# A change to a kernel

A Trainium2 kernel in raw Bass. Each change is traced through the code before it is run; then its result is given, and at the end why.

## The inputs

From the reference program:

~~~python
D_MODEL = 1024
BATCH = 1
SEQ = 512
DEPTH = 2
CHUNK = 64
Q_BLOCK = 128
N_MIXERS = 2
N_CONV_LAYERS = (DEPTH + 1) // 2
N_ATTN_LAYERS = DEPTH // 2
CONV_WIDTH = 31
N_HEADS = 8
HEAD_DIM = D_MODEL // N_HEADS // 2
V_DIM = 2 * HEAD_DIM
N_GROUPS = 4
EXPERTS_PER_GROUP = 8
N_EXPERTS = N_GROUPS * EXPERTS_PER_GROUP
TOP_K = 2
D_EXPERT = D_MODEL // 2
ROW_BLOCK = 256
EPS = 1e-6
kernel_name = "hybrid_conv_diffattn_hmoe"
_drawn_inputs = setup_inputs
def setup_inputs(seed: int = 0) -> dict:
    key = jax.random.key(seed)
    ks = iter(jax.random.split(key, 32))
    f32 = jnp.float32
    def nrm(shape, scale):
        return jax.random.normal(next(ks), shape, f32) * scale
    def gain(shape):
        return 1.0 + nrm(shape, 0.02)
    D, NC, NA = D_MODEL, N_CONV_LAYERS, N_ATTN_LAYERS
    return {
        "x": nrm((BATCH, SEQ, D), 1.0),
        "norm1_g": gain((DEPTH, D)),
        "norm2_g": gain((DEPTH, D)),
        "conv_w_in": nrm((NC, D, 2 * D), D ** -0.5),
        "conv_b_in": nrm((NC, 2 * D), 0.02),
        "conv_dw": nrm((NC, CONV_WIDTH, D), CONV_WIDTH ** -0.5),
        "conv_dw_b": nrm((NC, D), 0.02),
        "conv_ln_g": gain((NC, D)),
        "conv_ln_b": nrm((NC, D), 0.02),
        "conv_w_out": nrm((NC, D, D), D ** -0.5),
        "conv_b_out": nrm((NC, D), 0.02),
        "attn_w_qkv": nrm((NA, D, 3 * D), D ** -0.5),
        "attn_q_g": gain((NA, HEAD_DIM)),
        "attn_k_g": gain((NA, HEAD_DIM)),
        "attn_lq1": nrm((NA, HEAD_DIM), 0.1),
        "attn_lk1": nrm((NA, HEAD_DIM), 0.1),
        "attn_lq2": nrm((NA, HEAD_DIM), 0.1),
        "attn_lk2": nrm((NA, HEAD_DIM), 0.1),
        "attn_subln_g": gain((NA, V_DIM)),
        "attn_w_o": nrm((NA, D, D), D ** -0.5),
        "moe_w_grp": nrm((DEPTH, D, N_GROUPS), D ** -0.5),
        "moe_b_grp": nrm((DEPTH, N_GROUPS), 0.01),
        "moe_w_exp": nrm((DEPTH, D, N_EXPERTS), D ** -0.5),
        "moe_b_exp": nrm((DEPTH, N_EXPERTS), 0.01),
        "moe_w1": nrm((DEPTH, N_EXPERTS, D, D_EXPERT), D ** -0.5),
        "moe_w3": nrm((DEPTH, N_EXPERTS, D, D_EXPERT), D ** -0.5),
        "moe_w2": nrm((DEPTH, N_EXPERTS, D_EXPERT, D), D_EXPERT ** -0.5),
    }
def setup_inputs(seed=0):
    import zlib
    import numpy as np
    out = dict(_drawn_inputs(seed))
    spreads = {}
    factors = {'attn_q_g': 4.045,
     'attn_k_g': 3.078,
     'attn_lq1': 5.234,
     'attn_subln_g': 2.832,
     'moe_b_grp': 8.0,
     'moe_b_exp': 3.95}
    for name, (base, spread) in spreads.items():
        noise = np.random.default_rng([zlib.crc32(name.encode()), seed]).standard_normal(out[name].shape)
        drawn = base * np.exp(spread * noise) if base else spread * noise
        out[name] = __import__('jax').numpy.asarray(drawn.astype(out[name].dtype))
    for name, factor in factors.items():
        out[name] = (out[name] * factor).astype(out[name].dtype)
    return out
~~~

## The kernel

This version passes the check below. Parts that the changes do not touch are left out, as marked.

~~~python
import math
from contextlib import ExitStack
import concourse.bass as bass
from concourse import mybir
F32 = mybir.dt.float32
F16 = mybir.dt.float16
BF16 = mybir.dt.bfloat16
I32 = mybir.dt.int32
ALU = mybir.AluOpType
ACT = mybir.ActivationFunctionType
AX = mybir.AxisListType
P = 128
D = 1024
T = 512
NT = T // P
NC = D // P
EPS = 1e-6
# ... lines 18 to 23 stand in the diff
GROUPS = 4
PER_GROUP = 8
EXPERTS = GROUPS * PER_GROUP
D_EXPERT = 512
ROUTES = GROUPS + EXPERTS
SLOTS = 64
ASSIGN = 2 * T
# ... lines 31 to 34 left out
UNIT = 4096
BIG = 3.0e38
FAR = 2048
LAYERS = 2
MIX_UNITS = (6, 8)
MOE_UNITS = 3 * EXPERTS - 4
FIRST = (0, MIX_UNITS[0] + MOE_UNITS)
ROUTE_LOADS = 16 * (12 + 4 * LAYERS)
LAMBDA_INIT = 0.8 - 0.6 * math.exp(-0.3 * 1)
def trunk(nc, x, norm1_g, norm2_g, conv_w_in, conv_b_in, conv_dw, conv_dw_b, conv_ln_g, conv_ln_b,
# ... lines 45 to 48 left out
    def sb(name, shape, dt=F32):
        return ctx.enter_context(nc.sbuf_tensor(name, shape, dt))
    def sem(name):
        return ctx.enter_context(nc.semaphore(name))
    with ctx:
        x_res = sb("x_res", [P, NT, D])
        hT = sb("hT", [P, NC, T])
        ring = sb("ring", [P, RING, UNIT])
        area1 = sb("area1", [P, UNIT])
        area2 = sb("area2", [P, UNIT])
        area3 = sb("area3", [P, UNIT])
        scratch = sb("scratch", [P, 5632])
        ident = sb("ident", [P, P])
        ones = sb("ones", [P, P])
        halves = sb("halves", [P, P])
        iota_slot = sb("iota_slot", [P, P])
# ... lines 65 to 68 left out
        token2 = sb("token2", [P, 2, NT])
        assign2 = sb("assign2", [P, 2, NT])
        far_in = sb("far_in", [P, 1])
# ... lines 72 to 80 left out
        chan = sb("chan", [P, NC, TAPS + 5])
# ... lines 82 to 85 left out
        gates = sb("gates", [P, 2, NT])
        gain_sb = sb("gain_sb", [P, LAYERS, NC])
# ... lines 88 to 94 stand in the diff
        bank = [banks2[i // 2][:, i % 2, :] for i in range(8)]
        xn_dram = [nc.dram_tensor(f"xn_dram{l}", [2 * T, D // 2], F32, kind="Internal").ap() for l in range(LAYERS)]
        y_dram = [nc.dram_tensor(f"y_dram{l}", [2 * ASSIGN, D // 2], F32, kind="Internal").ap() for l in range(LAYERS)]
# ... lines 98 to 108 left out
        ssq_done, std_done, xn_done = sem("ssq_done"), sem("std_done"), sem("xn_done")
        rstd_done = sem("rstd_done")
        xt_ready, xt_taken = sem("xt_ready"), sem("xt_taken")
        x_done = sem("x_done")
# ... lines 113 to 118 stand in the diff
        xn_stored, logits_ready, exp_in, exp_done = sem("xn_stored"), sem("logits_ready"), sem("exp_in"), sem("exp_done")
# ... lines 120 to 126 stand in the diff
        v_ready, v_done = sem("v_ready"), sem("v_done")
        s_ready, m_done, p_done, a_done = sem("s_ready"), sem("m_done"), sem("p_done"), sem("a_done")
        aT_ready, aT_done, o_ready, o_done, o_sq = sem("aT_ready"), sem("aT_done"), sem("o_ready"), sem("o_done"), sem("o_sq")
        on_std, on_done, oT_ready, oT_done = sem("on_std"), sem("on_done"), sem("oT_ready"), sem("oT_done")
        lam_sum, lam_exp = sem("lam_sum"), sem("lam_exp")
        names = ("xT_ready", "xT_taken", "up_ready", "silu_done", "h_done", "hid_ready", "hid_taken", "y_ready", "y_taken")
        main = [{n: sem(f"{n}_main{l}") for n in names} for l in range(LAYERS)]
        over = [{n: sem(f"{n}_over{l}") for n in names} for l in range(LAYERS)]
        xe_loaded = [[sem(f"xe_loaded{l}_{s}") for s in range(2)] for l in range(LAYERS)]
        y_stored = [[sem(f"y_stored{l}_{s}") for s in range(2)] for l in range(LAYERS)]
# ... lines 137 to 140 left out
        at_copied = [sem(f"at_copied{l}") for l in range(LAYERS)]
# ... lines 142 to 146 left out
        def alone(eng):
            eng.sem_inc(waits_alone, 1)
# ... lines 149 to 157 left out
        def w_chunks(n):
            return unit(n).rearrange("p (c n) -> p c n", c=NC)
        xn = area1[:].rearrange("p (t f) -> p t f", t=NT)
        sq_ct = area1[:].rearrange("p (c t) -> p c t", c=NC)
        uT = area2[:].rearrange("p (c t) -> p c t", c=NC)
        chan_rows = area3[0:TAPS + 5, 0:D]
        b_wide = area2[:, 0:D]
        PAD = TAPS - 1
        u_buf = [scratch[:, b * (T + PAD):(b + 1) * (T + PAD)] for b in range(2)]
        base = 2 * (T + PAD)
        sg = [scratch[:, base + b * T:base + (b + 1) * T] for b in range(2)]
# ... lines 169 to 187 stand in the diff
        tmp2 = scratch[:, 1024:1280]
        pick = [r2(512 + 128 * k, 128).rearrange("p (t e) -> p t e", t=NT) for k in range(2)]
        both = r2(768, 64).bitcast(F16).rearrange("p (t e) -> p t e", t=NT)
# ... lines 191 to 202 left out
        hot_slot = scratch[:, 2048:2048 + NT * P].bitcast(F16).rearrange("p (k s) -> p k s", k=2 * NT)
# ... lines 204 to 237 left out
        def mix_bank(l, k):
            return bank[k % 4 + 2 * l]
# ... lines 240 to 246 left out
        N_MOE = (1, 3)
        @block.sync
        def _(sp):
# ... lines 250 to 253 left out
            def moe_weights(l, freed, meanwhile):
# ... lines 255 to 258 left out
                def w1_of(e):
                    return w1v[e]
                def w3_of(e):
                    return w3v[e]
                def w2_of(e):
                    return w2v[e]
                def to_ring(r, src, *free):
                    n = n0 + r
                    sp.wait_ge(*free)
                    load_unit(unit(n), src, unit_loaded[n % RING])
                def to_extra(k, src, *free):
                    sp.wait_ge(*free)
                    load_unit(extra_units[k], src, extra_loaded[k])
                up, y = main[l]["up_ready"], main[l]["y_ready"]
                to_ring(0, w1_of(0), *freed[0])
                to_ring(1, w3_of(0), *freed[1])
                to_ring(2, w1_of(1), *freed[2])
                to_ring(3, w3_of(1), *freed[3])
# ... lines 277 to 296 stand in the diff
                n_over = sp.value_load(ctl[0:1, 0:1], min_val=0, max_val=OVER)
                def over_tile(j, freed=None):
                    e = sp.value_load(ctl[0:1, bass.ds(j + 1, 1)], min_val=0, max_val=EXPERTS - 1)
                    for k, w in enumerate((w1_of(e), w3_of(e), w2_of(e))):
                        if freed:
# ... lines 302 to 308 stand in the diff
                        sp.wait_ge(over[l]["y_ready"], j)
                        alone(sp)
                        over_tile(j)
            w_in, w_out = conv_w_in[0], conv_w_out[0]
            for t in range(NT):
                sp.dma_start(x_res[:, t, :], x[0, t * P:(t + 1) * P, :]).then_inc(x_loaded[t], 16)
# ... lines 315 to 345 left out
            done = main[0]
            def qkv_unit(n):
                mix_unit(n0 + n, cols_dram(w_qkv, qkv_cols[n]))
# ... lines 349 to 357 stand in the diff
            sp.wait_ge(moe_over, 1)
            for t in range(NT):
                sp.wait_ge(y_loaded[t], 16)
# ... lines 361 to 372 left out
        def _(pool):
            g = nc.gpsimd
            linked = [0]
            def link(ins):
                linked[0] += 1
                ins.then_inc(pool_chain, 1)
                pool.wait_ge(pool_chain, linked[0])
# ... lines 380 to 407 left out
            for t in range(NT):
# ... lines 409 to 415 stand in the diff
                    if w > 1:
                        pool.wait_ge(tap_added, k - 1)
                    g.tensor_tensor(pacc[ct % 2], pacc[ct % 2], tap[(k - 1) % TAP_BUFS], ALU.add).then_inc(tap_added, 1)
            def moe_rows(l):
                m, o = main[l], over[l]
                def gather(s, e, wait_at):
                    g.tensor_copy(at_in[:, s:s + 1], rows_in[:, bass.ds(e, 1)]).then_inc(at_copied[l], 1)
                    pool.wait_ge(at_copied[l], wait_at)
                    alone(pool)
# ... lines 425 to 430 stand in the diff
                    g.tensor_copy(at_out[:, s:s + 1], rows_out[:, bass.ds(e, 1)]).then_inc(at_copied[l], 1)
                    pool.wait_ge(at_copied[l], wait_at)
                    alone(pool)
                    g.indirect_dma_start(out=y_dram[l][:, :],
                                         out_offset=bass.IndirectOffsetOnAxis(ap=at_out[:, s:s + 1], axis=0),
                                         in_=y_sb[s], in_offset=None,
                                         bounds_check=2 * ASSIGN - 1, oob_is_err=False).then_inc(y_stored[l][s], 16)
# ... lines 438 to 454 stand in the diff
                        scatter(s, i * 2 + s, i * 4 + (2 * s + 3))
                next_rows(EXPERTS - 1, 1, 2 * EXPERTS - 6)
                scatter(0, EXPERTS - 4, 2 * EXPERTS - 5)
                def over_gather(j):
                    g.tensor_copy(at_in[:, 0:1], rows_in[:, bass.ds(j + EXPERTS, 1)]).then_inc(at_copied_over[l], 1)
# ... lines 460 to 464 left out
                def over_scatter(j):
# ... lines 466 to 469 left out
                    g.indirect_dma_start(out=y_dram[l][:, :],
                                         out_offset=bass.IndirectOffsetOnAxis(ap=at_out[:, 0:1], axis=0),
                                         in_=y_sb[0], in_offset=None,
                                         bounds_check=2 * ASSIGN - 1, oob_is_err=False).then_inc(over_y[l], 16)
# ... lines 474 to 476 left out
                with pool.If(n_over > 0):
# ... lines 478 to 484 stand in the diff
                with pool.If(n_over > 1):
                    with pool.Fori(1, n_over) as j:
# ... lines 487 to 492 left out
        def _(act):
            a = nc.scalar
            linked = [0]
            def link(ins):
                linked[0] += 1
                ins.then_inc(act_chain, 1)
                act.wait_ge(act_chain, linked[0])
# ... lines 500 to 516 left out
            def squares(ct):
                act.wait_ge(conv_done, ct + 1)
                a.activation(sq_ct[:, ct, :], uT[:, ct, :], ACT.Square).then_inc(sq_done, 1)
            act.wait_ge(chan_taken, 1)
            def gate(ct):
# ... lines 522 to 529 stand in the diff
                for w in range(POOL_TAPS):
                    k = ct * (POOL_TAPS - 1) + w - 1
                    dst = pacc[ct % 2] if w == 0 else tap[k % TAP_BUFS]
# ... lines 533 to 543 stand in the diff
                act.wait_ge(ln_x, ct + 1)
                a.activation(uT[:, ct, :], uT[:, ct, :], ACT.Silu, bias=chan[:, ct, TAPS + 2:TAPS + 3],
                             scale=chan[:, ct, TAPS + 1:TAPS + 2]).then_inc(ln_done, 1)
# ... lines 547 to 558 left out
            def silu_of(sems, s, e1):
                act.wait_ge(sems["up_ready"], e1)
                a.activation(s_sb[s][SLOTS:P, :], bank[2 + s][0:SLOTS, :], ACT.Silu).then_inc(sems["silu_done"], 1)
            def take_y(sems, s, e1):
                act.wait_ge(sems["y_ready"], e1)
                a.activation(y_sb[s], bank[6 + s][:], ACT.Copy).then_inc(sems["y_taken"], 1)
            def experts(l):
                m = main[l]
                def step(e, s, first=False):
                    silu_of(m, s, e + 1)
                    if not first:
                        act.wait_ge(y_stored[l][1 - s], e * 8 - (16 - 8 * s))
                    take_y(m, 1 - s, e)
# ... lines 572 to 583 stand in the diff
                    act.wait_ge(y_stored[l][0], 16 * (EXPERTS // 2))
                    with act.Fori(0, n_over) as j:
                        silu_of(over[l], 0, j + 1)
                        take_y(over[l], 0, j + 1)
                for s in range(2):
                    act.wait_ge(y_stored[l][s], 16 * (EXPERTS // 2))
                act.wait_ge(moe_over, l + 1)
                for t in range(NT):
                    act.dma_start(y_in[t], y_dram[l][4 * t * P:4 * (t + 1) * P, :].rearrange("(p r) f -> p (r f)", r=4)
                                  ).then_inc(y_loaded[t], 16)
            route(0)
            act.wait_ge(lists_done, 1)
            experts(0)
            for t in range(NT):
                norm_stats(N_PRE[1], t)
                normalise(N_PRE[1], t)
# ... lines 600 to 634 left out
            for h, g, e in attention_steps():
# ... lines 636 to 655 left out
                if e is not None:
                    act.wait_ge(o_sq, NT * (e + 1))
                    cols = slice(NT * e, NT * (e + 1))
                    a.activation(o_std[:, cols], o_ssq[:, cols], ACT.Sqrt, bias=eps[:], scale=1.0 / P).then_inc(on_std, 1)
                if h is not None:
                    act.wait_ge(q_ss, h + 1)
                    a.activation(q_std, q_ss_bank, ACT.Sqrt, bias=eps[:], scale=1.0 / HEAD_DIM).then_inc(q_root, 1)
                    act.wait_ge(k_ss, h + 1)
                    a.activation(k_std, k_ss_bank[:], ACT.Sqrt, bias=eps[:], scale=1.0 / HEAD_DIM).then_inc(k_root, 1)
            route(1)
            act.wait_ge(lists_done, 2)
            experts(1)
        @block.vector
        def _(dve):
            v = nc.vector
            linked = [0]
            def link(ins):
                linked[0] += 1
                ins.then_inc(dve_chain, 1)
                dve.wait_ge(dve_chain, linked[0])
# ... lines 676 to 696 left out
            def gated(ct):
                ub = u_buf[ct % 2]
                dve.wait_ge(gate_done, ct + 1)
                if ct >= 2:
                    dve.wait_ge(tap_made, (ct - 1) * POOL_TAPS)
                v.scalar_tensor_tensor(ub[:, PAD:PAD + T], bank[2 * (ct % 2)][:], chan[:, ct, TAPS + 3:TAPS + 4], sg[ct % 2],
                                       ALU.add, ALU.mult).then_inc(u_done, 1)
            gated(0)
            for ct in range(NC):
# ... lines 706 to 712 stand in the diff
                        dve.wait_ge(bias_added, NT)
                    if k >= 2:
                        dve.wait_ge(dve_taps, k0 + k - 1)
                    elif ct >= 1:
                        dve.wait_ge(conv_done, ct)
                    if k < 2:
                        ins = v.tensor_scalar(acc, ub[:, w:w + T], chan[:, ct, w:w + 1],
                                              chan[:, ct, TAPS:TAPS + 1] if k == 0 else 0.0, ALU.mult, ALU.add)
# ... lines 721 to 744 stand in the diff
                for n in range(2):
                    for t in range(NT):
                        k = NT * n + t
                        dve.wait_ge(mix_ready, 8 * l + k + 1)
# ... lines 749 to 758 left out
            bt = lambda ap, k: ap.unsqueeze(2).to_broadcast([P, ap.shape[1], k])
# ... lines 760 to 766 stand in the diff
                one = lambda ap: ap[:, t:t + 1]
# ... lines 768 to 785 left out
                v.tensor_tensor(both[:, t, :], pick[0][:, t, :], pick[1][:, t, :], ALU.add).then_inc(picks_done, 1)
            def slots(l, lo, hi):
# ... lines 788 to 807 stand in the diff
                cmp_e = cmp.rearrange("p (e s) -> p e s", s=STEPS)
                link(v.tensor_tensor(cmp_e, bt(count, STEPS), steps[:].unsqueeze(1).to_broadcast([P, EXPERTS, STEPS]), ALU.is_gt))
# ... lines 810 to 823 left out
                link(v.tensor_tensor(v8(5), v8(5), v8(0), ALU.add))
# ... lines 825 to 835 stand in the diff
                link(v.tensor_reduce(over_e[0:1, 1:OVER + 1], oc, AX.X, ALU.add))
                link(v.tensor_copy(over_e[0:1, 0:1], tiles_inc[0:1, EXPERTS - 1:EXPERTS]))
                v.tensor_scalar(ctl[:], over_e[0:1, :], float(EXPERTS), None, ALU.min).then_inc(ctl_done, 1)
                dve.wait_ge(lists2_ready, l + 1)
                v.tensor_scalar(rows_out[:], bank[6][:, 0:TILES], far_out[:], None, ALU.add).then_inc(lists2_done, 1)
# ... lines 841 to 847 left out
            def take_xT(l, sems, s, e1):
                n = N_MOE[l]
                dve.wait_ge(sems["xT_ready"], e1)
                v.tensor_tensor(xeT[s].rearrange("p j h k -> p (j h) k"),
                                bank[s][:].rearrange("p (c k) -> p c k", k=SLOTS),
                                gain_jh[n], ALU.mult).then_inc(sems["xT_taken"], 1)
# ... lines 854 to 864 left out
            def experts(l):
                m = main[l]
                def step(e, s):
# ... lines 868 to 874 stand in the diff
                        step(i * 2 + (1 + q), 1 - q)
# ... lines 876 to 980 left out
        def _(pe):
# ... lines 982 to 996 left out
            def stay_warm(n, dst):
                for _ in range(n):
                    mm(dst[:], ident[:], x_res[:, 0, 0:512], start=True, stop=True)
# ... lines 1000 to 1004 left out
            for t in range(NT):
# ... lines 1006 to 1013 stand in the diff
                for ct in range(NC):
# ... lines 1015 to 1017 left out
            for ct in range(NC):
# ... lines 1019 to 1029 left out
                if ct == 3:
                    pe.wait_ge(chan_taken, 1)
# ... lines 1032 to 1043 stand in the diff
                        if n == 1:
# ... lines 1045 to 1056 stand in the diff
                transpose_xn(N_MOE[l], NT - 1)
            def logits(l, t):
# ... lines 1059 to 1067 left out
            def route(l):
# ... lines 1069 to 1071 left out
                pe.wait_ge(picks_done, NT * l + end)
                for t in range(end):
# ... lines 1074 to 1094 stand in the diff
                last.then_inc(lists_ready, 1)
            def lists2(l):
# ... lines 1097 to 1103 left out
                last.then_inc(sems["xT_ready"], 1)
            def up(sems, s, w1, w3, e1):
                pe.wait_ge(sems["xT_taken"], e1)
# ... lines 1107 to 1114 left out
            def hid_T(sems, s, e1):
                pe.wait_ge(sems["h_done"], e1)
                alone(pe)
                for j in range(4):
                    last = nc.tensor.transpose(bank[4 + s][:, j * SLOTS:(j + 1) * SLOTS], h_sb[s][:, j:j + 509:4],
                                               ident[0:SLOTS, 0:SLOTS])
                last.then_inc(sems["hid_ready"], 1)
# ... lines 1122 to 1129 left out
            def experts(l):
                m = main[l]
                n0 = FIRST[l] + MIX_UNITS[l]
                def in_ring(r, i=0):
                    n = n0 + r
                    return unit(n), unit_loaded[n % RING], i * 16 + 16 * (n // RING + 1)
                def in_extra(k):
                    return extra_units[k], extra_loaded[k], 16 * (l + 1)
                def up_step(e, s, w1, w3):
                    pe.wait_ge(w1[1], w1[2])
# ... lines 1140 to 1146 stand in the diff
                    if not first:
                        pe.wait_ge(m["y_taken"], e - 1)
# ... lines 1149 to 1163 stand in the diff
                step(4, 0, in_ring(7), in_ring(8), in_ring(9))
                step(5, 1, in_ring(10), in_ring(11), in_ring(12))
                with pe.Fori(0, EXPERTS // 2 - 4) as i:
# ... lines 1167 to 1175 stand in the diff
                pe.wait_ge(ctl_done, l + 1)
# ... lines 1177 to 1350 left out
~~~

## The check

Each version is built for the chip and then run in the instruction-level simulator with its race detector on. The run must end, and the outputs must be finite and agree with the reference within bounds. A version can fail by a data race, a semaphore race, a deadlock, NaN or inf, wrong values, a read of memory that it has not written, or a refusal by the build. The simulator fills memory that was never written with NaN and refuses most reads of bytes that still belong to an earlier tile.

## Change 1, to the kernel above

~~~diff
--- before.py
+++ after.py
@@ -18,6 +18,8 @@
 TAPS = 31
 TAP_BUFS = 3
 POOL_TAPS = 12
+PE_TAPS = 21
+ROWS = 32
 HEADS = 8
 HEAD_DIM = 64
 CHUNK = 64
@@ -88,7 +90,6 @@
         ctl = sb("ctl", [1, 1 + OVER], I32)
         rows_in = sb("rows_in", [P, TILES], I32)
         rows_out = sb("rows_out", [P, TILES], I32)
-        rows_first = sb("rows_first", [P, 2], I32)
         at_in = sb("at_in", [P, 2], I32)
         at_out = sb("at_out", [P, 2], I32)
         banks2 = [ctx.enter_context(nc.psum_tensor(f"banks{2 * i}_{2 * i + 1}", [P, 2, 512], F32)) for i in range(4)]
@@ -113,6 +114,7 @@
         chan_ready, chan_taken = sem("chan_ready"), sem("chan_taken")
         glu_ready, gate_done, u_done = sem("glu_ready"), sem("gate_done"), sem("u_done")
         tap_made, tap_added, conv_done, sq_done = sem("tap_made"), sem("tap_added"), sem("conv_done"), sem("sq_done")
+        diag_done, pe_taps_done, ln_rs, ln_wide = sem("diag_done"), sem("pe_taps_done"), sem("ln_rs"), sem("ln_wide")
         stats_ready, ln_var, ln_std, ln_x, ln_done = sem("stats_ready"), sem("ln_var"), sem("ln_std"), sem("ln_x"), sem("ln_done")
         bias_loaded, bias_added = sem("bias_loaded"), sem("bias_added")
         mix_ready, mix_taken = sem("mix_ready"), sem("mix_taken")
@@ -120,7 +122,7 @@
         picks_done, ranks_ready, hot_done, lists_ready, lists_done = (
             sem("picks_done"), sem("ranks_ready"), sem("hot_done"), sem("lists_ready"), sem("lists_done"))
         lists2_ready, lists2_done, ctl_done = sem("lists2_ready"), sem("lists2_done"), sem("ctl_done")
-        slots_done, first_ready, first_done = sem("slots_done"), sem("first_ready"), sem("first_done")
+        hot_first_done = sem("hot_first_done")
         qk_ready, qk_sq, q_ss, k_ss, q_copied, q_root, k_root, q_rs_done, k_done = (
             sem("qk_ready"), sem("qk_sq"), sem("q_ss"), sem("k_ss"), sem("q_copied"), sem("q_root"), sem("k_root"),
             sem("q_rs_done"), sem("k_done"))
@@ -169,19 +171,22 @@
         tap = [scratch[:, base + (2 + b) * T:base + (3 + b) * T] for b in range(TAP_BUFS)]
         pacc = [scratch[:, base + (5 + b) * T:base + (6 + b) * T] for b in range(2)]
         sums = (bank[6], bank[7])
-        ln_mu = area3[:, 1024:1024 + T]
-        ln_r = area3[:, 1024 + T:1024 + 2 * T]
-        ln_t = area3[:, 1024 + 2 * T:1024 + 3 * T]
+        diag = [area3[:, w * P:(w + 1) * P] for w in range(PE_TAPS)]
+        ln_mu, ln_r, ln_t = (area3[:, (PE_TAPS + k) * P:(PE_TAPS + k + 1) * P] for k in range(3))
+        mu_wide, r_wide = bank[6], bank[7]
         xe = [scratch[:, s * 512:(s + 1) * 512] for s in range(2)]
         xeT = [scratch[:, 1024 + s * 512:1536 + s * 512].rearrange("p (j h k) -> p j h k", j=4, h=2) for s in range(2)]
         s_sb = [scratch[:, 2048 + s * 512:2560 + s * 512] for s in range(2)]
         h_sb = [scratch[0:SLOTS, 3072 + s * 512:3584 + s * 512] for s in range(2)]
         hidT = [scratch[:, 4096 + s * 256:4352 + s * 256].rearrange("p (j k) -> p j k", j=4) for s in range(2)]
         y_sb = [scratch[:, 4608 + s * 512:5120 + s * 512] for s in range(2)]
-        extra_units = (area3[:], hT[:].rearrange("p c t -> p (c t)"), area1[:], area2[:])
+        extra_units = (area3[:], area2[:], hT[:].rearrange("p c t -> p (c t)"), area1[:])
         r2 = lambda a, n: scratch[:, 3264 + a:3264 + a + n]
         lg = r2(0, NT * ROUTES).rearrange("p (t r) -> p t r", t=NT)
-        first_tok = r2(832, 2 * NT).bitcast(F16).rearrange("p (k t e) -> p k t e", k=2, e=2)
+        miss = r2(832, 2 * NT).rearrange("p (t e) -> p t e", e=2)
+        place = r2(832 + 2 * NT, 2 * NT).rearrange("p (t e) -> p t e", e=2)
+        hot_first = scratch[:, 1280:1280 + NT * P].rearrange("p (t e s) -> p t e s", t=NT, e=2)
+        first_xT = banks2[0][:].rearrange("p b (c e k) -> p (b c) e k", e=2, k=SLOTS)
         sel = r2(256, NT * EXPERTS).rearrange("p (t e) -> p t e", t=NT)
         tmp = r2(384, NT * EXPERTS).rearrange("p (t e) -> p t e", t=NT)
         picks = r2(512, 256)
@@ -277,20 +282,27 @@
                 to_ring(4, w2_of(0), *freed[4])
                 to_ring(5, w1_of(2), *freed[5])
                 to_extra(0, w3_of(2), mix_ready, 8 * (l + 1))
-                to_extra(1, w2_of(1), logits_ready, NT * (l + 1))
-                to_extra(2, w1_of(3), xn_stored, 16 * NT * (l + 1))
-                to_extra(3, w3_of(3), xe_loaded[l][1], 16)
+                to_extra(1, w2_of(1), mix_ready, 8 * (l + 1))
+                to_extra(2, w1_of(3), logits_ready, NT * (l + 1))
+                sp.wait_ge(xn_stored, 16 * NT * (l + 1))
+                to_extra(3, w3_of(3), main[l]["xT_ready"], 2)
                 to_ring(6, w2_of(2), up, 1)
                 to_ring(7, w1_of(4), up, 1)
                 to_ring(8, w3_of(4), up, 2)
                 to_ring(9, w2_of(3), up, 2)
                 to_ring(10, w1_of(5), y, 1)
                 to_ring(11, w3_of(5), up, 3)
-                with sp.Fori(1, EXPERTS // 2 - 2) as i:
+                with sp.Fori(1, EXPERTS // 2 - 3) as i:
                     for s in range(2):
                         to_ring(3 * s, w2_of(i * 2 + (s + 2)), y, i * 2 + (s + 1))
                         to_ring(3 * s + 1, w1_of(i * 2 + (s + 4)), up, i * 2 + (s + 3))
                         to_ring(3 * s + 2, w3_of(i * 2 + (s + 4)), up, i * 2 + (s + 3))
+                to_ring(MOE_UNITS - 8, w2_of(EXPERTS - 4), y, EXPERTS - 5)
+                to_ring(MOE_UNITS - 7, w1_of(EXPERTS - 2), up, EXPERTS - 3)
+                to_ring(MOE_UNITS - 6, w3_of(EXPERTS - 2), up, EXPERTS - 3)
+                to_ring(MOE_UNITS - 5, w1_of(EXPERTS - 1), y, EXPERTS - 4)
+                to_ring(MOE_UNITS - 4, w3_of(EXPERTS - 1), up, EXPERTS - 2)
+                to_ring(MOE_UNITS - 3, w2_of(EXPERTS - 3), up, EXPERTS - 2)
                 to_ring(MOE_UNITS - 2, w2_of(EXPERTS - 2), y, EXPERTS - 3)
                 to_ring(MOE_UNITS - 1, w2_of(EXPERTS - 1), up, EXPERTS - 1)
                 sp.wait_ge(ctl_done, l + 1)
@@ -302,7 +314,7 @@
                             sp.wait_ge(*freed[k])
                         load_unit(unit(n0 + MOE_UNITS + 3 + k), w, over_w[l] if k < 2 else over_w2[l])
                 with sp.If(n_over > 0):
-                    over_tile(0, ((up, EXPERTS), (y, EXPERTS - 1), (y, EXPERTS)))
+                    over_tile(0, ((y, EXPERTS - 2), (y, EXPERTS - 1), (y, EXPERTS)))
                 meanwhile()
                 with sp.If(n_over > 1):
                     with sp.Fori(1, n_over) as j:
@@ -349,9 +361,8 @@
             def first_qkv():
                 sp.wait_ge(done["up_ready"], EXPERTS - 1)
                 qkv_unit(0)
-                sp.wait_ge(done["y_ready"], EXPERTS - 2)
+                sp.wait_ge(done["up_ready"], EXPERTS)
                 qkv_unit(1)
-                sp.wait_ge(done["up_ready"], EXPERTS)
                 qkv_unit(2)
             moe_weights(0, [(glu_ready, 4)] * 2 + [(glu_ready, 8)] * 2 + [(mix_ready, 4), (mix_ready, 8)], first_qkv)
             sp.wait_ge(done["y_ready"], EXPERTS)
@@ -409,7 +420,7 @@
                 pool.wait_ge(xn_done, t + 1)
                 g.tensor_tensor(x_res[:, t, :], x_res[:, t, :], b_wide, ALU.add).then_inc(bias_added, 1)
             k = 0
-            for ct in range(NC):
+            for ct in range(NC - 1):
                 for w in range(1, POOL_TAPS):
                     k += 1
                     pool.wait_ge(tap_made, ct * POOL_TAPS + w + 1)
@@ -425,6 +436,16 @@
                     g.indirect_dma_start(out=xe[s], out_offset=None, in_=xn_dram[l][:, :],
                                          in_offset=bass.IndirectOffsetOnAxis(ap=at_in[:, s:s + 1], axis=0),
                                          bounds_check=2 * T - 1, oob_is_err=False).then_inc(xe_loaded[l][s], 16)
+                def last_scatter(s, e, wait_at):
+                    pool.wait_ge(y_stored[l][s], 16 * (e // 2))
+                    g.tensor_copy(at_out[:, s:s + 1], rows_out[:, e:e + 1]).then_inc(at_copied[l], 1)
+                    pool.wait_ge(at_copied[l], wait_at)
+                    pool.wait_ge(m["y_taken"], e + 1)
+                    alone(pool)
+                    g.indirect_dma_start(out=y_dram[l][:, :],
+                                         out_offset=bass.IndirectOffsetOnAxis(ap=at_out[:, s:s + 1], axis=0),
+                                         in_=y_sb[s], in_offset=None,
+                                         bounds_check=2 * ASSIGN - 1, oob_is_err=False).then_inc(y_stored[l][s], 16)
                 def scatter(s, e, wait_at):
                     pool.wait_ge(m["y_taken"], e + 1)
                     alone(pool)
@@ -438,17 +459,13 @@
                 pool.wait_ge(x_done, 8 * l + 4)
                 for s in range(2):
                     link(g.memset(xe[s], 0.0))
-                pool.wait_ge(first_done, l + 1)
+                pool.wait_ge(lists_done, l + 1)
                 pool.wait_ge(xn_stored, 16 * NT * (l + 1))
-                for s in range(2):
-                    g.indirect_dma_start(out=xe[s], out_offset=None, in_=xn_dram[l][:, :],
-                                         in_offset=bass.IndirectOffsetOnAxis(ap=rows_first[:, s:s + 1], axis=0),
-                                         bounds_check=2 * T - 1, oob_is_err=False).then_inc(xe_loaded[l][s], 16)
-                pool.wait_ge(lists2_done, l + 1)
                 def next_rows(e, s, wait_at):
                     pool.wait_ge(m["xT_ready"], e - 1)
                     gather(s, e, wait_at)
                 next_rows(2, 0, 1)
+                pool.wait_ge(lists2_done, l + 1)
                 with pool.Fori(0, EXPERTS // 2 - 2) as i:
                     for s in range(2):
                         next_rows(i * 2 + (s + 3), 1 - s, i * 4 + (2 * s + 2))
@@ -478,7 +495,7 @@
                     pool.wait_ge(m["xT_ready"], EXPERTS - 1)
                     over_gather(0)
                 for e in range(EXPERTS - 3, EXPERTS):
-                    scatter(e % 2, e, EXPERTS + e - 1)
+                    last_scatter(e % 2, e, EXPERTS + e - 1)
                 with pool.If(n_over > 0):
                     pool.wait_ge(y_stored[l][0], 16 * (EXPERTS // 2))
                     over_scatter(0)
@@ -522,8 +539,14 @@
                 act.wait_ge(glu_ready, ct + 1)
                 a.activation(sg[ct % 2], bank[2 * (ct % 2) + 1][:], ACT.Sigmoid,
                              bias=chan[:, ct, TAPS + 4:TAPS + 5]).then_inc(gate_done, 1)
+            def next_diag():
+                w = diags[0]
+                if w < PE_TAPS:
+                    a.activation(diag[w], ident[:], ACT.Copy, scale=chan[:, NC - 1, w:w + 1]).then_inc(diag_done, 1)
+                diags[0] += 1
+            diags = [0]
             gate(0)
-            for ct in range(NC):
+            for ct in range(NC - 1):
                 act.wait_ge(u_done, ct + 1)
                 if ct >= 2:
                     act.wait_ge(conv_done, ct - 1)
@@ -533,11 +556,16 @@
                     if w >= 1 and k >= TAP_BUFS:
                         act.wait_ge(tap_added, k - TAP_BUFS + 1)
                     a.activation(dst, u_buf[ct % 2][:, w:w + T], ACT.Copy, scale=chan[:, ct, w:w + 1]).then_inc(tap_made, 1)
-                    if w == POOL_TAPS // 2 and ct + 1 < NC:
+                    if w == (POOL_TAPS // 2 if ct < NC - 2 else 4):
                         gate(ct + 1)
-                if ct >= 1:
+                    if 1 <= ct < NC - 2 and w % 2 == 1 and w >= 3:
+                        next_diag()
+                    if ct == NC - 2 and w == 5:
+                        squares(ct - 1)
+                if 1 <= ct < NC - 2:
                     squares(ct - 1)
-            squares(NC - 1)
+            for ct in (NC - 2, NC - 1):
+                squares(ct)
             act.wait_ge(ln_var, 1)
             a.activation(ln_r, ln_t, ACT.Sqrt, bias=eps[:]).then_inc(ln_std, 1)
             for ct in range(NC):
@@ -572,12 +600,15 @@
                 silu_of(m, 0, 1)
                 step(1, 1, first=True)
                 step(2, 0, first=True)
-                with act.Fori(0, EXPERTS // 2 - 2) as i:
+                with act.Fori(0, EXPERTS // 2 - 3) as i:
                     for q in range(2):
                         step(i * 2 + (3 + q), 1 - q)
-                step(EXPERTS - 1, 1)
-                act.wait_ge(y_stored[l][1], 8 * EXPERTS - 16)
-                take_y(m, 1, EXPERTS)
+                step(EXPERTS - 3, 1)
+                silu_of(m, 0, EXPERTS - 1)
+                silu_of(m, 1, EXPERTS)
+                for e in range(EXPERTS - 3, EXPERTS):
+                    act.wait_ge(y_stored[l][e % 2], 16 * (e // 2))
+                    take_y(m, e % 2, e + 1)
                 act.wait_ge(ctl_done, l + 1)
                 n_over = act.value_load(ctl[0:1, 0:1], min_val=0, max_val=OVER)
                 with act.If(n_over > 0):
@@ -706,7 +737,8 @@
                 ub = u_buf[ct % 2]
                 dve.wait_ge(u_done, ct + 1)
                 k0 = tap_count[0]
-                for k, w in enumerate(range(POOL_TAPS, TAPS)):
+                taps = range(POOL_TAPS if ct < NC - 1 else PE_TAPS, TAPS)
+                for k, w in enumerate(taps):
                     acc = sums[k % 2]
                     dst = uT[:, ct, :] if w == TAPS - 1 else acc
                     if ct == 0 and w >= TAPS - 2:
@@ -721,24 +753,32 @@
                     else:
                         ins = v.scalar_tensor_tensor(dst, ub[:, w:w + T], chan[:, ct, w:w + 1], acc, ALU.mult, ALU.add)
                     ins.then_inc(dve_taps, 1)
-                tap_count[0] += TAPS - POOL_TAPS
-                if ct + 1 < NC:
+                    if ct == NC - 2 and k == 3:
+                        gated(NC - 1)
+                tap_count[0] += len(taps)
+                if ct + 1 < NC - 1:
                     gated(ct + 1)
                 dve.wait_ge(dve_taps, tap_count[0])
-                dve.wait_ge(tap_added, (ct + 1) * (POOL_TAPS - 1))
-                last = sums[(TAPS - POOL_TAPS) % 2]
-                link(v.tensor_tensor(last, pacc[ct % 2], last, ALU.add))
-                v.tensor_tensor(uT[:, ct, :], uT[:, ct, :], last, ALU.add).then_inc(conv_done, 1)
+                last = sums[len(taps) % 2]
+                if ct < NC - 1:
+                    dve.wait_ge(tap_added, (ct + 1) * (POOL_TAPS - 1))
+                    link(v.tensor_tensor(last, pacc[ct % 2], last, ALU.add))
+                    v.tensor_tensor(uT[:, ct, :], uT[:, ct, :], last, ALU.add).then_inc(conv_done, 1)
+                else:
+                    link(v.tensor_tensor(uT[:, ct, :], uT[:, ct, :], last, ALU.add))
+                    dve.wait_ge(pe_taps_done, 1)
+                    v.tensor_tensor(uT[:, ct, :], uT[:, ct, :], bank[0][:], ALU.add).then_inc(conv_done, 1)
             dve.wait_ge(stats_ready, 1)
-            link(v.tensor_scalar(ln_mu, bank[4][:], 1.0 / D, None, ALU.mult))
+            link(v.tensor_scalar(ln_mu, bank[4][:, 0:P], 1.0 / D, None, ALU.mult))
             link(v.tensor_tensor(ln_t, ln_mu, ln_mu, ALU.mult))
-            link(v.scalar_tensor_tensor(ln_t, bank[5][:], 1.0 / D, ln_t, ALU.mult, ALU.subtract))
+            link(v.scalar_tensor_tensor(ln_t, bank[5][:, 0:P], 1.0 / D, ln_t, ALU.mult, ALU.subtract))
             v.tensor_scalar(ln_t, ln_t, 0.0, None, ALU.max).then_inc(ln_var, 1)
             dve.wait_ge(ln_std, 1)
-            link(v.reciprocal(ln_r, ln_r))
+            v.reciprocal(ln_r, ln_r).then_inc(ln_rs, 1)
+            dve.wait_ge(ln_wide, 1)
             for ct in range(NC):
-                link(v.tensor_tensor(uT[:, ct, :], uT[:, ct, :], ln_mu, ALU.subtract))
-                v.tensor_tensor(uT[:, ct, :], uT[:, ct, :], ln_r, ALU.mult).then_inc(ln_x, 1)
+                link(v.tensor_tensor(uT[:, ct, :], uT[:, ct, :], mu_wide, ALU.subtract))
+                v.tensor_tensor(uT[:, ct, :], uT[:, ct, :], r_wide, ALU.mult).then_inc(ln_x, 1)
             def add_mix(l):
                 if l == 0:
                     dve.wait_ge(bias_added, NT)
@@ -760,7 +800,6 @@
             picks_kte = picks.rearrange("p (k t e) -> p k t e", k=2, t=NT)
             tmp_kte = tmp2.rearrange("p (k t e) -> p k t e", k=2, t=NT)
             slot_kt = v8(1).rearrange("p (k t) -> p k t", k=2)
-            hot_kts = hot_slot.rearrange("p (k t) s -> p k t s", k=2)
             def choose(l, t):
                 dve.wait_ge(logits_ready, NT * l + t + 1)
                 dve.wait_ge(rstd_done, 4 * N_MOE[l] + t + 1)
@@ -788,20 +827,24 @@
                 dve.wait_ge(ranks_ready, 2 * l + (1 if hi < NT else 2))
                 n = hi - lo
                 ranks = bank[4][:, lo * EXPERTS:hi * EXPERTS].rearrange("p (t e) -> p t e", e=EXPERTS)
+                first = slice(lo, hi)
+                link(v.tensor_scalar(miss[:, first, :], both[:, first, 0:2], -float(FAR), float(FAR), ALU.mult, ALU.add))
+                link(v.tensor_tensor(place[:, first, :], ranks[:, :, 0:2], miss[:, first, :], ALU.add))
+                v.tensor_tensor(hot_first[:, first].rearrange("p t e s -> p (t e) s"),
+                                iota_slot[:, 0:SLOTS].unsqueeze(1).to_broadcast([P, 2 * n, SLOTS]),
+                                bt(place[:, first, :].rearrange("p t e -> p (t e)"), SLOTS), ALU.is_equal).then_inc(hot_first_done, 1)
                 link(v.tensor_tensor(tmp_kte[:, :, lo:hi, :], picks_kte[:, :, lo:hi, :],
                                      ranks.unsqueeze(1).to_broadcast([P, 2, n, EXPERTS]), ALU.mult))
                 link(v.tensor_reduce(slot_kt[:, :, lo:hi], tmp_kte[:, :, lo:hi, :], AX.X, ALU.add))
-                for k in range(2):
-                    v.tensor_tensor(first_tok[:, k, lo:hi, :], picks_kte[:, k, lo:hi, 0:2], bt(token2[:, k, lo:hi], 2), ALU.mult)
-                    ins = v.tensor_tensor(hot_kts[:, k, lo:hi, :], iota_slot[:].unsqueeze(1).to_broadcast([P, n, P]),
-                                          bt(slot_kt[:, k, lo:hi], P), ALU.is_equal)
-                ins.then_inc(slots_done, 1)
+            def take_first(l, s):
+                m = main[l]
+                dve.wait_ge(m["xT_ready"], 2)
+                v.tensor_tensor(xeT[s].rearrange("p j h k -> p (j h) k"), first_xT[:, :, s, :], gain_jh[N_MOE[l]],
+                                ALU.mult).then_inc(m["xT_taken"], 1)
             def route(l):
                 slots(l, 0, NT - 1)
                 choose(l, NT - 1)
                 slots(l, NT - 1, NT)
-                dve.wait_ge(first_ready, l + 1)
-                v.tensor_scalar(rows_first[:], bank[4][:, 304:306], far_in[:], None, ALU.add).then_inc(first_done, 1)
                 v.tensor_tensor(g_dif, lg[:, :, 0:GROUPS], bt(v4(0), GROUPS), ALU.subtract).then_inc(exp_in, 1)
                 v.tensor_tensor(v4(3), v4(5), v4(2), ALU.subtract).then_inc(exp_in, 1)
                 count = bank[4][:, P:P + EXPERTS]
@@ -825,11 +868,12 @@
                 link(v.tensor_tensor(hot_slot, iota_slot[:].unsqueeze(1).to_broadcast([P, 2 * NT, P]), bt(v8(4), P), ALU.is_equal))
                 link(v.tensor_tensor(hot_tile, iota_tile[:].unsqueeze(1).to_broadcast([P, 2 * NT, TILES]), bt(v8(5), TILES), ALU.is_equal))
                 v.tensor_tensor(hot_token, hot_tile, bt(token2[:].rearrange("p k t -> p (k t)"), TILES), ALU.mult).then_inc(hot_done, 1)
+                take_first(l, 0)
                 dve.wait_ge(hot_done, 2 * l + 1)
                 v.tensor_tensor(hot_tile, hot_tile, bt(assign2[:].rearrange("p k t -> p (k t)"), TILES), ALU.mult).then_inc(hot_done, 1)
                 dve.wait_ge(lists_ready, l + 1)
                 v.tensor_scalar(rows_in[:], bank[4][:, 256:256 + TILES], far_in[:], None, ALU.add).then_inc(lists_done, 1)
-                take_xT(l, main[l], 0, 1)
+                take_first(l, 1)
                 oc = over_cmp[0:1, :].rearrange("p (j e) -> p j e", e=EXPERTS)
                 link(v.tensor_tensor(oc, tiles_inc[0:1, :].unsqueeze(1).to_broadcast([1, OVER, EXPERTS]),
                                      iota_tile[0:1, 0:OVER].unsqueeze(2).to_broadcast([1, OVER, EXPERTS]), ALU.is_le))
@@ -868,7 +912,6 @@
                     take_hid(m, 1 - s, e)
                     take_xT(l, m, 1 - s, e + 2)
                     hidden(m, s, e + 1)
-                take_xT(l, m, 1, 2)
                 hidden(m, 0, 1)
                 with dve.Fori(0, EXPERTS // 2 - 1) as i:
                     for q in range(2):
@@ -1006,8 +1049,23 @@
                 transpose_xn(N_PRE[0], t)
             def stats(ct):
                 pe.wait_ge(sq_done, ct + 1)
-                mm(bank[4][:], ones[:], uT[:, ct, :], start=ct == 0, stop=ct == NC - 1)
-                return mm(bank[5][:], ones[:], sq_ct[:, ct, :], start=ct == 0, stop=ct == NC - 1)
+                for dst, src in ((bank[4], uT), (bank[5], sq_ct)):
+                    for t in range(NT):
+                        last = mm(dst[t * ROWS:(t + 1) * ROWS, 0:P], ones[:, 0:ROWS], src[:, ct, t * P:(t + 1) * P],
+                                  start=ct == 0, stop=ct == NC - 1)
+                return last
+            def last_taps(lo, hi):
+                if lo == 0:
+                    pe.wait_ge(diag_done, PE_TAPS)
+                    pe.wait_ge(u_done, NC)
+                for w in range(lo, hi):
+                    last = mm(bank[0][:], diag[w], u_buf[(NC - 1) % 2][:, w:w + T], start=w == 0, stop=w == PE_TAPS - 1)
+                return last
+            def spread(dst, src):
+                for t in range(NT):
+                    last = mm(dst[:, t * P:(t + 1) * P], ident[:, t * ROWS:t * ROWS + 1].to_broadcast([P, P]), src,
+                              start=True, stop=True)
+                return last
             def columns():
                 pe.wait_ge(params_loaded, 16 * 7)
                 R = TAPS + 5
@@ -1032,12 +1090,26 @@
                 if ct >= 3:
                     stats(ct - 3)
             stats(NC - 3)
+            last_taps(0, PE_TAPS - 4)
             stats(NC - 2)
+            last_taps(PE_TAPS - 4, PE_TAPS).then_inc(pe_taps_done, 1)
             stats(NC - 1).then_inc(stats_ready, 1)
+            pe.wait_ge(ln_var, 1)
+            spread(mu_wide, ln_mu)
+            pe.wait_ge(ln_rs, 1)
+            spread(r_wide, ln_r).then_inc(ln_wide, 1)
             def mix_out(l, n0, src):
                 for n in range(2):
                     loaded(pe, n0 + n)
-                for n in range(2):
+                if l == 0:
+                    for c in range(NC):
+                        pe.wait_ge(ln_done, c + 1)
+                        for t in range(NT):
+                            last = mm(mix_bank(l, t)[:], src[:, c, t * P:(t + 1) * P], w_chunks(n0)[:, c, :],
+                                      start=c == 0, stop=c == NC - 1)
+                            if c == NC - 1:
+                                last.then_inc(mix_ready, 1)
+                for n in range(1 - l, 2):
                     for t in range(NT):
                         k = NT * n + t
                         dst = mix_bank(l, k)
@@ -1045,12 +1117,12 @@
                             pe.wait_ge(mix_taken, NT * l + t + 1)
                         for c in range(NC - 1 if k < ahead[l] else 0, NC):
                             if k == 0:
-                                pe.wait_ge((ln_done, oT_done)[l], c + 1)
+                                pe.wait_ge(oT_done, c + 1)
                             last = mm(dst[:], src[:, c, t * P:(t + 1) * P], w_chunks(n0 + n)[:, c, :],
                                       start=c == 0, stop=c == NC - 1)
-                            if n == 1 and t >= 1 and c == 0:
+                            if n == 1 and t >= 1 and c == 1:
                                 transpose_xn(N_MOE[l], t - 1)
-                            if n == 1 and t >= 1 and c == 4:
+                            if n == 1 and t >= 1 and c == 2:
                                 logits(l, t - 1)
                         last.then_inc(mix_ready, 1)
                 stay_warm(1, mix_bank(l, NT))
@@ -1074,21 +1146,26 @@
                     for u in range(t + 1):
                         last = mm(rank(t), ones16[:] if u < t else before16[:], both[:, u, :], start=u == 0, stop=u == t)
                 last.then_inc(ranks_ready, 1)
+                stay_warm(1, mix_bank(l, NT))
                 logits(l, end)
-                stay_warm(3, mix_bank(l, NT))
+                stay_warm(4, mix_bank(l, NT))
                 pe.wait_ge(picks_done, NT * l + NT)
-                pe.wait_ge(slots_done, 2 * l + 1)
+                pe.wait_ge(hot_first_done, 2 * l + 1)
                 for u in range(NT):
                     mm(rank(end), ones16[:] if u < end else before16[:], both[:, u, :], start=u == 0, stop=u == end)
                 for u in range(NT):
                     last = mm(count, ones16[:], both[:, u, :], start=u == 0, stop=u == end)
                 last.then_inc(ranks_ready, 1)
                 stay_warm(1, mix_bank(l, NT))
-                pe.wait_ge(slots_done, 2 * l + 2)
-                for a in range(2 * NT):
-                    last = mm(bank[4][:, 304:306], hot_slot[:, a, :], first_tok[:, a // NT, a % NT, :], start=a == 0, stop=a == 2 * NT - 1)
-                last.then_inc(first_ready, 1)
-                stay_warm(5, mix_bank(l, NT))
+                pe.wait_ge(xn_done, 4 * N_MOE[l] + NT)
+                pe.wait_ge(hot_first_done, 2 * l + 2)
+                for j in range(4):
+                    for h in range(2):
+                        k = 2 * j + h
+                        for t in range(NT):
+                            last = mm(bank[k // 4][:, k % 4 * P:(k % 4 + 1) * P], xn[:, t, h * 512 + j:h * 512 + j + 509:4],
+                                      hot_first[:, t].rearrange("p e s -> p (e s)"), start=t == 0, stop=t == NT - 1)
+                last.then_inc(main[l]["xT_ready"], 2)
                 pe.wait_ge(hot_done, 2 * l + 1)
                 for a in range(2 * NT):
                     last = mm(bank[4][:, 256:256 + TILES], hot_slot[:, a, :], hot_token[:, a, :], start=a == 0, stop=a == 2 * NT - 1)
@@ -1140,7 +1217,7 @@
                     pe.wait_ge(w3[1], w3[2])
                     up(m, s, w1[0], w3[0], e + 1).then_inc(m["up_ready"], 1)
                 def rows_step(e, s):
-                    pe.wait_ge(xe_loaded[l][s], e * 8 + (16 - 8 * s))
+                    pe.wait_ge(xe_loaded[l][s], e * 8 - 8 * s)
                     rows_T(m, s)
                 def down_step(e, s, w2, first=False):
                     pe.wait_ge(w2[1], w2[2])
@@ -1149,15 +1226,14 @@
                     down(m, s, w2[0], e + 1).then_inc(m["y_ready"], 1)
                 def step(e, s, w1, w3, w2, first=False):
                     up_step(e, s, w1, w3)
+                    if first:
+                        pe.wait_ge(lists_done, l + 1)
+                        pe.wait_ge(lists2_done, l + 1)
                     hid_T(m, 1 - s, e)
                     rows_step(e + 1, 1 - s)
                     down_step(e - 1, 1 - s, w2, first)
-                rows_step(0, 0)
+                up_step(0, 0, in_ring(0), in_ring(1))
                 lists2(l)
-                rows_step(1, 1)
-                up_step(0, 0, in_ring(0), in_ring(1))
-                pe.wait_ge(lists_done, l + 1)
-                pe.wait_ge(lists2_done, l + 1)
                 step(1, 1, in_ring(2), in_ring(3), in_ring(4), first=True)
                 step(2, 0, in_ring(5), in_extra(0), in_extra(1), first=True)
                 step(3, 1, in_extra(2), in_extra(3), in_ring(6))
@@ -1167,9 +1243,12 @@
                     for q in range(2):
                         r = 13 + 3 * q
                         step(i * 2 + (6 + q), q, in_ring(r, i), in_ring(r + 1, i), in_ring(r + 2, i))
-                step(EXPERTS - 2, 0, in_ring(MOE_UNITS - 7), in_ring(MOE_UNITS - 6), in_ring(MOE_UNITS - 5))
-                up_step(EXPERTS - 1, 1, in_ring(MOE_UNITS - 4), in_ring(MOE_UNITS - 3))
+                up_step(EXPERTS - 2, 0, in_ring(MOE_UNITS - 7), in_ring(MOE_UNITS - 6))
+                hid_T(m, 1, EXPERTS - 2)
+                rows_step(EXPERTS - 1, 1)
+                up_step(EXPERTS - 1, 1, in_ring(MOE_UNITS - 5), in_ring(MOE_UNITS - 4))
                 hid_T(m, 0, EXPERTS - 1)
+                down_step(EXPERTS - 3, 1, in_ring(MOE_UNITS - 3))
                 down_step(EXPERTS - 2, 0, in_ring(MOE_UNITS - 2))
                 hid_T(m, 1, EXPERTS)
                 down_step(EXPERTS - 1, 1, in_ring(MOE_UNITS - 1))
~~~

### Trace

1. Hunks in the diff's order.
 - Constants: `PE_TAPS`, `ROWS`. `rows_first` goes. New semaphores `diag_done`, `pe_taps_done`, `ln_rs`, `ln_wide`, `hot_first_done`; three old ones go.
 - Aliases: `diag` in area3 columns 0..2687, `ln_*` in 2688..3071, `mu_wide`/`r_wide` = banks 6/7, `extra_units` reordered, `miss`/`place` in r2(832..847), `hot_first` = scratch 1280..1791, `first_xT` = banks 0 and 1.
 - sync: extra loads, ring tail, over-tile and qkv waits.
 - Pool: channel tile 7 dropped, first gathers dropped, `last_scatter`.
 - ACT: diagonals, earlier `gate`/`squares`, expert tail.
 - DVE: tile 7 shortened, layer-norm on 128 columns, `hot_first`, `take_first`.
 - PE: quadrant `stats`, `last_taps`, `spread`, `mix_out`, first xT by matmul, `lists2` moved after `up_step(0, 0, ...)`, tail reorder.

2. Are all 21 diagonals made? `if 1 <= ct < NC - 2 and w % 2 == 1 and w >= 3` fires at w = 3, 5, 7, 9, 11 for ct 1..5, 25 calls, of which 21 emit. `pe.wait_ge(diag_done, PE_TAPS)` is met. They overwrite `chan_rows`, after ACT's `act.wait_ge(chan_taken, 1)`.

3. Can the convolution tail lock? ACT at ct=6 calls `gate(7)` at w=4, needing `glu_ready` 8, then `squares(5)` at w=5, needing `conv_done` 6. PE's GLU for tile 7 follows `stats(3)`, which needs `sq_done` 4, given at the end of ACT's ct=4. DVE's `gated(7)` waits `tap_made` 72, all of tiles 0..5. `conv_done` 6 precedes DVE's tile-6 taps. No cycle appears.

4. `last_taps` writes bank 0 after `pe.wait_ge(u_done, NC)`. Tile 6's GLU was the previous user of bank 0 and `gated(6)` read it before `u_done` 7. DVE adds bank 0 after `pe_taps_done`. `len(taps)` for tile 7 is 10, so `last = sums[0]`, which k=8 wrote; k=9 writes uT. The sum is complete: 21 taps from PE plus 10.

5. Does `start` in `stats` clear a neighbour? Four groups lie in bank 4 at partitions 32t..32t+31, M=32. The Trainium skill on PSUM states that `first_mm` clears one bank times the quadrants written, so each t clears only its own quadrant. `spread` then picks row 32t through `ident[:, t*ROWS:t*ROWS+1]`, giving src[32t, n] on all partitions, the mean of token 128t+n. PE waits `ln_var` and `ln_rs`; DVE waits `ln_wide`. Each `tensor_tensor` on uT has one PSUM input.

6. `mix_out` at l=0: c outermost, four banks 0..3, each with its own `start=c == 0`, `ln_done` c+1 before each c; four increments of `mix_ready`, then four more from n=1. The total stays 8. The n=1 pass waits `mix_taken` before bank reuse.

7. Extra units: area3 and area2 after `mix_ready` 8(l+1), hT after all logits, area1 after `xn_stored` and `xT_ready` 2. The new reader of xn is the first-xT matmul, whose last instruction gives `xT_ready`, so area1 is safe.

8. Ring tail (`RING` read as 6 from the 3*s slots and i*16 values; MOE_UNITS = 92). Unit 87 replaces 81 = w2(27), wait y 28. Unit 89 replaces 83 = w3(29), wait up 31. Unit 90 replaces 84 = w2(28), wait y 29. Unit 95 replaces 89 = w2(29), wait y 30, as `over_tile` now says. qkv units 92..94 replace 86..88, freed at up 31, 32, 32. PE consumes 85/86, 87/88, 89, 90, 91, matching the contents.

9. Gather counts: s=0 now loads 2, 4, ...; `e * 8 - 8 * s` gives 16 for e=2, 16 for e=3, 240 for e=31, the fifteenth gather of slot 1. `xT_ready` rises by 2 at once, then by 1 for e=2; `next_rows(2,...)` needs 1, e=3 needs 2, e=4 needs 3. The skill's overview says compute semaphores increment by 1; whether the builder refuses a 2 on a matmul is not shown.

10. `hot_first` (1280..1791) overlaps xeT[0] (1024..1535) and xeT[1] (1536..2047). `take_first` writes them after `xT_ready` 2, which the last reader of `hot_first` gives. Ordered. Whether `place` at r2(840) meets a hidden alias cannot be read.

11. Now the moved `lists2`. The old order was `rows_step(0, 0)`, `lists2(l)`, `rows_step(1, 1)`, `up_step(0, 0, ...)`. The new order is `up_step(0, 0, in_ring(0), in_ring(1))`, then `lists2(l)`. `up_step` ends with `.then_inc(m["up_ready"], 1)`, so `up_ready` 1 no longer implies that `lists2` has finished.
 Who acts on `up_ready` 1? ACT's `silu_of(m, 0, 1)`: `act.wait_ge(sems["up_ready"], e1)` and then a write to `s_sb[s][SLOTS:P, :]`, which is scratch[64:128, 2048:2560].
 What lies there? `hot_slot = scratch[:, 2048:2048+NT*P].bitcast(F16)`, columns 2048..2559: the same bytes on partitions 64..127.

12. Does `lists2` read `hot_slot`? Its body is left out. Its result in `bank[6][:, 0:TILES]` becomes `rows_out`, and DVE rebuilds `hot_tile` with `assign2` for it after `hot_done` 2l+1. The sister product, `hot_slot[:, a, :]` times `hot_token`, is the printed form, and `hot_slot` is the one-hot that puts slots on partitions. The read is therefore all but certain, on all 128 partitions.

13. Does another wait hold ACT back? Before `experts(0)` ACT waits `lists_done` 1. DVE gives that from `lists_ready`, which precedes `lists2` on PE. `silu_of(m, 0, 1)` is the first call in ACT's `experts`, and no ACT wait on `lists2_ready` or `lists2_done` is printed. PE's `pe.wait_ge(lists2_done, l + 1)` sits inside `step(1, 1, ..., first=True)` and stops only PE, from its `hid_T` on; Pool's copy guards only Pool.
 PE order does not help: the up matmul completes first and signals while the `lists2` matmuls still have to read. So ACT's write to `hot_slot` bytes and PE's read are unordered, in both layers.

14. Remaining places: `last_scatter` waits its earlier stores (e=29: 16*14) and keeps the copy count. ACT's tail takes y for 29, 30, 31 after `y_stored` 224, 240, 240. PE's tail runs `hid_T(m, 1, EXPERTS)` after `down_step(EXPERTS - 3, 1, ...)`, so hidT[1] is free. Nothing fails earlier on these lines.

15. Weighing: the convolution and normalisation lines close; the increment of 2 and hidden aliases are open but weak. The overlap in steps 11 to 13 is present on every schedule, for the order that `up_ready` used to carry is lost. Forecast: the race detector will report ACT's Silu write to `s_sb[0]` against PE's read of `hot_slot` in `lists2`.

Verdict before the run: it fails with a data race (chance of passing: 12 in 100).

### Result

The version failed with a data race.

~~~text
RaceCondition: Single-core race (core 0)
WRITE(scratch) without proper synchronization with prior op READ(scratch) which is PE instruction #467, but this WRITE is only synchronized with PE instructions through #466.
Prior Instruction I-4393 :  PE Matmult wait:S[hot_done]>=2 out=[dt.float32@banks6_7_set:[[1024, 128], [1, 47]]] in=[dt.float16@scratch_set+6144:[[11264, 128], [1, 47]], dt.float16@scratch_set+4096:[[11264, 128], [1, 128]]] start_tensor_calc=True stop_tensor_calc=False tile_size=(128, 128) tile_position=(0, 0) 
Current Instruction I-1468 : ACT Activation wait:S[up_ready_main0]>=1 out=[dt.float32@scratch_set+362496:[[5632, 64], [1, 512]]] in=[dt.float32@banks2_3_set:[[1024, 64], [1, 512]], 0, 1, 0] func=ActivationFunctionType.Silu  update:S[silu_done_main0]++1
~~~

## Trying a fix

Steps 11 to 13 found this. ACT's Silu writes scratch column 2048 onward after `up_ready_main0` 1, while PE's `lists2` Matmult #467 still reads `hot_slot` at byte 4096 per element width 2, the same column. ACT itself must wait for `lists2_ready`; PE's new order can stay.

~~~diff
--- before.py
+++ after.py
@@ -598,4 +598,5 @@
                         act.wait_ge(y_stored[l][1 - s], e * 8 - (16 - 8 * s))
                     take_y(m, 1 - s, e)
+                act.wait_ge(lists2_ready, l + 1)
                 silu_of(m, 0, 1)
                 step(1, 1, first=True)
~~~

`lists2_ready`, likely given by the last matmul of `lists2`, puts ACT's first write of `s_sb` after every read of `hot_slot` in both layers. No cycle arises: DVE's `route` already waits on it without ACT's Silu, and both increments come from PE in order. No space is added. What remains is a later fault that this one hid, such as an unseen alias of `place` or `hot_first`. Chance of passing: 72 in 100.

The patched version passed the check.

The run confirms that waiting for `lists2_ready` removes the race; the patched version was not run on a chip. The cause's "at byte 4096" is false: 4096 counts fp16 elements, so it is byte 8192, fp32 column 2048. Which instructions raise `lists2_ready` stayed a guess at left-out lines. The patch cures the fault and gives up only the overlap of ACT's first Silu with `lists2`; PE's new order stays.

## Why change 1 failed

The deciding rule comes from the message: one engine's write must be synchronised with another engine's prior read of the same bytes. In the passing kernel `lists2(l)` stood ahead of `up_step(0, 0, ...)`, so PE's own order made the later `up_ready` cover those reads.

A chip could be harmed (not run): the Trainium skill's big-picture page says engines synchronise only through semaphores and calls unsynchronised access to the same memory a real hazard.

The trace in hindsight. Steps 11 to 13 decided it.

Step 8 is false at "Unit 89 replaces 83 = w3(29), wait up 31": the code has `to_ring(MOE_UNITS - 3, w2_of(EXPERTS - 3), up, EXPERTS - 2)`, which is 30, and `up_step` for expert 29 gives exactly 30, so the load is still safe.

Step 12 rested on the left-out body of `lists2`; the message confirms the read. Step 8 inferred `RING` as 6 from the loop shape.

The result settles the doubt in step 9, since the build accepted the increment of 2. The patched version passes with the same `miss` and `place` aliases, so step 10's doubt showed no fault in the simulator.

To carry over. When work is moved past an instruction whose semaphore another engine waits on, list the reads and writes of the moved work that this semaphore used to cover, and check them against each waiter's later accesses to the same bytes, aliases included. Where one of the two is a write, some other order must hold between them, or a wait must be added.
